# A change to a kernel

A Trainium2 kernel in Tile. Each change is traced through the code before it is run; then its result is given, and at the end why.

## The inputs

From the reference program:

~~~python
D_MODEL = 1024
BATCH = 1
SEQ = 512
DEPTH = 1
DEC_BATCH = 8
DEC_SEQ = 1
PAST_LEN = 4096
PAGE_SIZE = 128
POOL_WINDOWS = (2, 4, 8, 16)
N_POOL_GROUPS = len(POOL_WINDOWS)
POOL_GROUP_DIM = D_MODEL // 8
POOL_DIM = N_POOL_GROUPS * POOL_GROUP_DIM
POOL_STATE = max(POOL_WINDOWS) - 1
SSD_HEAD_DIM = 64
SSD_HEADS = D_MODEL // SSD_HEAD_DIM
SSD_DIM = SSD_HEADS * SSD_HEAD_DIM
SSD_GROUPS = 2
SSD_STATE = 128
SSD_CONV = 4
SSD_CHUNK = 128
CONV_DIM = SSD_DIM + 2 * SSD_GROUPS * SSD_STATE
MIX_DIM = POOL_DIM + SSD_DIM
IN_DIM = POOL_DIM + SSD_DIM + CONV_DIM + SSD_HEADS
FFN_DIM = 2816
EPS = 1e-6
kernel_name = "hymba_pool_ssd_macaron_step"
_drawn_inputs = setup_inputs
def setup_inputs(seed: int = 0) -> dict:
    key = jax.random.key(seed)
    ks = jax.random.split(key, 24)
    f32 = jnp.float32
    nrm = lambda k, shape, s: jax.random.normal(k, shape, f32) * s
    gain = lambda k, shape: 1.0 + 0.05 * jax.random.normal(k, shape, f32)
    dt0 = jnp.exp(jax.random.uniform(ks[13], (DEPTH, SSD_HEADS), f32,
                                     np.log(1e-3).astype(np.float32), np.log(1e-1).astype(np.float32)))
    return {
        "x_prompt": nrm(ks[0], (BATCH, SEQ, D_MODEL), 1.0),
        "x_sample": nrm(ks[1], (DEC_BATCH, DEC_SEQ, D_MODEL), 1.0),
        "state_pool": nrm(ks[2], (DEPTH, DEC_BATCH, POOL_STATE, POOL_DIM), 1.0),
        "state_conv": nrm(ks[3], (DEPTH, DEC_BATCH, SSD_CONV - 1, CONV_DIM), 1.0),
        "state_ssm": nrm(ks[4], (DEPTH, DEC_BATCH, SSD_HEADS, SSD_HEAD_DIM, SSD_STATE), 0.1),
        "ffn1_norm": gain(ks[5], (DEPTH, D_MODEL)),
        "ffn1_w_gate": nrm(ks[6], (DEPTH, D_MODEL, FFN_DIM), D_MODEL ** -0.5),
        "ffn1_w_up": nrm(ks[7], (DEPTH, D_MODEL, FFN_DIM), D_MODEL ** -0.5),
        "ffn1_w_down": nrm(ks[8], (DEPTH, FFN_DIM, D_MODEL), FFN_DIM ** -0.5),
        "mix_norm": gain(ks[9], (DEPTH, D_MODEL)),
        "w_in": nrm(ks[10], (DEPTH, D_MODEL, IN_DIM), D_MODEL ** -0.5),
        "w_pool": nrm(ks[11], (DEPTH, N_POOL_GROUPS, POOL_GROUP_DIM, POOL_GROUP_DIM), POOL_GROUP_DIM ** -0.5),
        "pool_scale": gain(ks[12], (DEPTH, POOL_DIM)),
        "conv_w": nrm(ks[14], (DEPTH, SSD_CONV, CONV_DIM), SSD_CONV ** -0.5),
        "conv_b": nrm(ks[15], (DEPTH, CONV_DIM), 0.01),
        "dt_bias": dt0 + jnp.log(-jnp.expm1(-dt0)),
        "a_log": jnp.log(jax.random.uniform(ks[16], (DEPTH, SSD_HEADS), f32, 1.0, 16.0)),
        "d_skip": gain(ks[17], (DEPTH, SSD_HEADS)),
        "ssd_norm": gain(ks[18], (DEPTH, SSD_DIM)),
        "w_out": nrm(ks[19], (DEPTH, MIX_DIM, D_MODEL), MIX_DIM ** -0.5),
        "ffn2_norm": gain(ks[20], (DEPTH, D_MODEL)),
        "ffn2_w_gate": nrm(ks[21], (DEPTH, D_MODEL, FFN_DIM), D_MODEL ** -0.5),
        "ffn2_w_up": nrm(ks[22], (DEPTH, D_MODEL, FFN_DIM), D_MODEL ** -0.5),
        "ffn2_w_down": nrm(ks[23], (DEPTH, FFN_DIM, D_MODEL), FFN_DIM ** -0.5),
        "final_norm": gain(jax.random.fold_in(key, 99), (D_MODEL,)),
    }
def setup_inputs(seed=0):
    import zlib
    import numpy as np
    out = dict(_drawn_inputs(seed))
    spreads = {}
    factors = {'pool_scale': 3.169, 'conv_b': 3.067, 'd_skip': 2.942, 'ffn2_norm': 3.977}
    for name, (base, spread) in spreads.items():
        noise = np.random.default_rng([zlib.crc32(name.encode()), seed]).standard_normal(out[name].shape)
        drawn = base * np.exp(spread * noise) if base else spread * noise
        out[name] = __import__('jax').numpy.asarray(drawn.astype(out[name].dtype))
    for name, factor in factors.items():
        out[name] = (out[name] * factor).astype(out[name].dtype)
    return out
~~~

## The kernel

This version passes the check below. Parts that the changes do not touch are left out, as marked.

~~~python
# ... lines 1 to 3 stand in the diff
import concourse.tile as tile
from concourse import mybir
from concourse._compat import with_exitstack
F32 = mybir.dt.float32
F32R = mybir.dt.float32r
AF = mybir.ActivationFunctionType
ALU = mybir.AluOpType
PSUM = bass.MemoryType.PSUM
DRAM = bass.MemoryType.DRAM
P = 128
D = 1024
SEQ = 512
NS = 8
NT = SEQ + NS
HB = NT // 2
HALVES = (slice(0, HB), slice(HB, NT))
KD = D // P
FFN = 2816
KF = FFN // P
EPS = 1e-6
NH = 16
CH = 128
NC = SEQ // CH
WINDOWS = (2, 4, 8, 16)
# ... lines 28 to 33 stand in the diff
CONV_PLAN = (
    "b0 b1 d0 b2 b3 x0 x1 v0 d1 x2 x3 d2 X0 p0 y0 c0 A0 p1 x4 m0 x5 B0 c1 p2 m1 A1 x6 c2 A2 B1 x7 X1 m2 A3"
)
GATE_PLAN = (
    "z0 B2 A4 z1 B3 p3 z2 B4 s2 z3 c3 A5 s2 z4 m3 B5 s2 A6 z5 e0 s2 G0 z6 A7 z7 B6 s2 o0 H0 s2 o1 B7 s2 o2 s2 G1 "
    "o3 g0 g1 H1 g2 g3"
# ... lines 40 to 44 left out
LP = SAMPLE_P + 16 * NS
# ... lines 46 to 51 left out
NVEC = _o
@with_exitstack
def tile_trunk_step(ctx: ExitStack, tc: tile.TileContext, ins: dict, outs: dict):
    nc = tc.nc
    def pool(name, side, **kw):
        return tc.alloc_tile_pool(name=name, bufs=1, side=side, reuse_waits="tile", **kw)
# ... lines 58 to 64 stand in the diff
        return ps[0].tile([P, 512], F32, tag="ps", name=name)
    vx = act.tile([P, NVEC + KD * NT], F32, tag="h", name="h")
    vec = vx[:, :NVEC]
    h = vx[:, NVEC:].rearrange("p (d t) -> p d t", d=KD)
    def v(name, i, n=P):
        return vec[:n, VEC[name] + i : VEC[name] + i + 1]
    ones = cst.tile([P, P], F32, tag="ones", name="ones")
# ... lines 72 to 74 left out
    def queued(*ins):
        stack = ExitStack()
        for i in ins:
            stack.enter_context(tc.issue_after(i))
        return stack
    def raw_pair(name):
        return wp.tile([P, 2, 1024], F32, tag="raw", bufs=2, name=f"raw_{name}")
    half, ends, added = [], [], []
    def raw_tile(name):
        if not half:
# ... lines 85 to 92 stand in the diff
        cast = nc.scalar.copy(h, src)
        with queued(*then):
            low = nc.vector.tensor_tensor(out=l, in0=src, in1=h.bitcast(F32), op=ALU.subtract)
        ends[:] = cast.ins, low.ins
        return hi, lo
    def load_unit(src, n, name, then=()):
        raw = raw_tile(name)[:, :n]
        nc.sync.dma_start(out=raw, in_=src)
        return split(raw, n, name, wp, 3, ("whi", "wlo"), then)
    def mm3(ps, whi, wlo, xhi, xlo, start, stop, pin=False, **kw):
        first = nc.tensor.matmul(ps, whi, xhi, start=start, stop=False, **kw)
        if pin:
            tc.keep_in_program_order(first)
        nc.tensor.matmul(ps, whi, xlo, start=False, stop=False, **kw)
        nc.tensor.matmul(ps, wlo, xhi, start=False, stop=stop, **kw)
    def ws(w, k, m=P):
        return w[:, k * m : (k + 1) * m]
# ... lines 110 to 116 left out
    def prep(nx, norm, d, hs, name):
        xh, xl, acc, _ = nx
        g = v(norm, d)
        nc.scalar.activation(out=xh[:, d, hs], in_=h[:, d, hs], func=AF.Copy, scale=g)
        nc.vector.scalar_tensor_tensor(out=xl[:, d, hs], in0=h[:, d, hs], scalar=g, in1=xh[:, d, hs].bitcast(F32),
                                       op0=ALU.mult, op1=ALU.subtract)
        sumsq(acc, d, hs, name)
    def sumsq(acc, d, hs, name):
        n = hs.stop - hs.start
        if d == 0:
            nc.scalar.activation(out=acc[:, hs], in_=h[:, d, hs], func=AF.Square)
        else:
# ... lines 129 to 139 stand in the diff
    def rstd(r, acc, hs, width, name, pin=False):
        ps = bank(f"psr_{name}")[:, : hs.stop - hs.start]
        for k, sq in enumerate(acc):
            mm = nc.tensor.matmul(ps, ones, sq, start=k == 0, stop=k == len(acc) - 1)
            if pin:
# ... lines 145 to 147 left out
        return root.ins, recip.ins
    def rstds(nx, name, pin=False):
        for b, hs in enumerate(HALVES):
            ends = rstd(nx[3], [nx[2][:, hs]], hs, D, f"{name}{b}", pin)
        return ends
# ... lines 153 to 188 stand in the diff
        def plain_load(self, f, j=None, us=(0, 1), queue=nc.sync):
            if f not in self.raw:
                self.raw[f] = raw_pair(f"{self.i}_{f}")
            src = ins[f"w{self.i}gu"]
            for u in us:
                if j is None:
                    nc.sync.dma_start(out=self.raw[f][:, u], in_=src[2 * f + u])
# ... lines 196 to 199 left out
        def plain(self, f, xg, j, us=(0, 1), pin=False):
            for u in us:
# ... lines 202 to 204 left out
                        bs = [ps[0].tile([P, 512], F32, tag="A", bufs=2, name=f"{n}{b}") for b in range(2)]
                    else:
                        t = ps[0].tile([P, 2, 512], F32, tag="BE", bufs=2, name=n)
                        bs = [t[:, 0], t[:, 1], t]
                    self.banks[f, u] = bs
                for q in range(2):
                    for b, slot in enumerate(((0, 1), (3, 2))):
                        mm = nc.tensor.matmul(self.banks[f, u][b][:, :HB], ws(self.raw[f][:, u], j + 4 * q),
                                              xg[:, slot[q]], start=j == q == 0, stop=j == 3 and q == 1,
                                              skip_group_check=True)
                        if pin and q == b == 0:
# ... lines 216 to 223 stand in the diff
                else:
# ... lines 225 to 257 stand in the diff
                queue.dma_start(out=s1[:, 0], in_=src[2 * f][:, :512])
                queue.dma_start(out=s1[:, 1], in_=src[2 * f + 1][:, 512:])
# ... lines 260 to 280 stand in the diff
                self.load(f, *self.behind.get(f, ((), (), False)))
                n = f"{self.i}_{f}"
                self.A[f] = ps[0].tile([P, 512], F32, tag="A", bufs=2, name=f"A{n}")
                self.BE[f] = ps[0].tile([P, 2, 512], F32, tag="BE", bufs=2, name=f"BE{n}")
                self.ac[f] = [self.wx.tile([P, 2, HB], F32, tag="ac", bufs=3, name=f"ac{n}_{q}") for q in range(2)]
            if p != 1 and 4 not in self.w[f]:
                self.quarter(f, self.held[f])
# ... lines 288 to 297 stand in the diff
            if keep is not None:
                nc.scalar.copy(keep, out[:, :HB])
# ... lines 300 to 318 stand in the diff
                hi = lo + n
                last = hi == KF
                for f in range(self.direct if c == 0 else lo + 1, hi if last else hi + 1):
                    self.step(f)
                if last:
                    self.product(KF - 1, 4)
                    with tc.high_priority():
                        self.close(KF - 1)
                    wd = before()
                else:
                    self.product(hi + 1, 1)
                    self.product(hi, 4)
                    self.close(hi)
                if last and wd is not None:
                    self.down_by_half(c, lo, last_chunk, wd)
                else:
                    self.down(c, lo, hi, last_chunk if last else None)
                lo = hi
# ... lines 337 to 348 left out
        def down(self, c, lo, hi, after):
            n = hi - lo
            banks, units = {}, {}
            def part(d, ks):
                if d not in units:
                    units[d] = load_unit(ins[f"w{self.i}d"][d, :, lo * P : hi * P], n * P, f"{self.i}d{d}_{c}")
                    banks[d] = ps[0].tile([P, 2, 512], F32, tag="BE", bufs=2, name=f"dn{self.i}_{d}_{c}")
                wh, wl = units[d]
                for b in range(2):
                    for k in ks:
# ... lines 359 to 365 stand in the diff
                                               op1=ALU.mult)
                if after is None:
                    nc.vector.tensor_tensor(out=hd, in0=t, in1=hd, op=ALU.add)
                    return
                for b, hs in enumerate(HALVES):
                    nc.vector.tensor_tensor(out=h[:, d, hs], in0=t[:, b], in1=h[:, d, hs], op=ALU.add)
                    after(d, b, hs)
            first = 0
            if after is not None:
                part(0, range(n - 1))
                part(1, range(n - 1))
                part(0, range(n - 1, n))
                done(0)
                part(1, range(n - 1, n))
                done(1)
                first = 2
            for d in range(first, KD):
                self.state_steps(c, d)
                part(d, range(n))
                if d == KD - 1 and self.i == 2 and c == 1:
                    self.behind[hi + 2] = (), tuple(ends), False
                done(d)
        def down_by_half(self, c, lo, after, wd):
            n = KF - lo
            banks, units = {}, []
            for d in range(KD):
                self.state_steps(c, d)
                src, name = ins[f"w{self.i}d"][d, :, lo * P :], f"{self.i}d{d}_{c}"
                raw = raw_tile(name)[:, : n * P]
                nc.sync.dma_start(out=raw, in_=src)
                if d < 4:
                    home = (wp, 3, ("whi", "wlo")) if d < 2 else (self.wx, 2, ("shi", "slo"))
                    units.append(split(raw, n * P, name, *home))
                    continue
                hi, lw = (wd.tile([P, n * P], F32R, tag=t, bufs=KD - 4, name=f"{t}_{name}") for t in ("dhi", "dlo"))
# ... lines 401 to 403 left out
            def part(d, b, ks):
                if (d, b) not in banks:
                    if b == 0 and d in (2, 3):
                        banks[d, b] = bank(f"dh{self.i}_{d}{b}")
                    elif d % 2:
                        banks[d, b] = ps[0].tile([P, 512], F32, tag="A", bufs=2, name=f"dh{self.i}_{d}{b}")
                    else:
                        t = ps[0].tile([P, 2, 512], F32, tag="BE", bufs=2, name=f"dh{self.i}_{d}{b}")
                        banks[d, b] = t[:, 0]
                wh, wl = units[d]
                for k in ks:
                    g = self.g[lo + k]
                    mm3(banks[d, b][:, :HB], ws(wh, k), ws(wl, k), g[:, 0, b], g[:, 1, b], k == 0, k == n - 1,
                        pin=b == 1 and k == 0 and d != 1)
            def done(d, b):
                hs = HALVES[b]
                t = self.wx.tile([P, 2, HB], F32, tag="tg", bufs=2, name=f"th{self.i}_{d}{b}")[:, 0]
# ... lines 421 to 424 left out
            for d in range(3):
                part(d, 0, range(n - 1))
            for b in range(2):
                for d in range(KD):
                    part(d, b, range(n - 1, n) if b == 0 and d < 3 else range(n))
                    done(d, b)
    def ffn_psum(name):
# ... lines 432 to 441 stand in the diff
    def x_load(d):
        q = slice(NVEC + d * NT if d else 0, NVEC + (d + 1) * NT)
        nc.sync.dma_start(out=vx[:, q], in_=ins["x"][:, q])
    for j in range(KD // 2):
        x_load(j)
        ffn1.plain_load(0, j, (0,), nc.sync if j else nc.scalar)
        ffn1.plain_load(0, j, (1,))
# ... lines 449 to 458 stand in the diff
                root, recip = ffn1.scales(pin=True)
        ffn1.plain(0, xg1[j], j, (0,), pin=last)
        ffn1.plain(0, xg1[j], j, (1,))
# ... lines 462 to 468 stand in the diff
            ffn1.keep(0, (0, 1))
        with queued(root):
            late.pop(0)()
        with queued(root, recip):
            late.pop()()
    for j in range(KD // 2):
        ffn1.plain(1, xg1[j], j, (1,))
    with tc.high_priority():
        ffn1.keep(1, (0,))
    with tc.high_priority():
        ffn1.behind[2] = ((ffn1.plain_out(0),),) * 2 + (True,)
    ffn1.plain_out(1)
    nx2, xa = [], []
    def before1():
        xt1.release()
        xa.append(pool("xa", "left"))
    def after1(d, b, hs):
# ... lines 486 to 495 stand in the diff
        ffn_psum("ppf2")
# ... lines 497 to 502 stand in the diff
            with tc.high_priority():
# ... lines 504 to 510 stand in the diff
        f2["ffn"].plain(0, f2[j], j)
        last = j == KD // 2 - 1
# ... lines 513 to 519 stand in the diff
    ps[0] = tc.alloc_tile_pool(name="ppm", bufs=8, space=PSUM, reuse_waits="tile")
    mixer(tc, ins, outs, dict(locals()))
    f2["xg"].release()
    xa[0].release()
    g2 = f2["ffn"].gp = pool("g2", "left")
    f2["st"] = pool("st2", "left")
    f2["ffn"].states = f2["states"](f2["st"])
# ... lines 527 to 531 left out
    last = act.tile([P, NT], F32, tag="acc", name="acc_last")
    res = []
    def before2():
        f2["xt"].release()
        f2["hg"] = pool("hg", "right")
        res.append(f2["hg"].tile([P, KD, NT], F32, tag="hg", name="hg"))
        res.append(f2["hg"].tile([P, NT], F32, tag="rl", name="r_last"))
        return f2["hg"]
    todo, late = [], []
    def after2(d, b, hs):
        hg = res[0]
# ... lines 543 to 546 left out
        if b and d >= KD - 2:
            late.append(tmp.tile([P, HB], F32, tag="ta", name=f"sq_last{d}"))
# ... lines 549 to 559 left out
    def finish(b, sqs):
        hs, hg, rl = HALVES[b], *res
        ps = bank(f"psl{b}")
        for k, sq in enumerate(sqs):
# ... lines 564 to 570 left out
        def out(d, n):
            tc.keep_in_program_order(
                nc.vector.tensor_tensor(out=hg[:, d : d + n, hs], in0=hg[:, d : d + n, hs],
                                        in1=rl[:, hs].unsqueeze(1).to_broadcast([P, n, HB]), op=ALU.mult))
            nc.sync.dma_start(out=outs["y"][:, d : d + n, hs], in_=hg[:, d : d + n, hs])
        todo.extend([lambda q=q: inverse(q) for q in quarters])
# ... lines 577 to 583 stand in the diff
    cst, act, wp, tmp, dr, pool = (e[x] for x in ("cst", "act", "wp", "tmp", "dr", "pool"))
    ones, queued, squared = e["ones"], e["queued"], tuple(e["added"])
    bank, load_unit, mm3, ws, v, rstd, rstds, vec, h, nx2, raw_tile, open_f2, fin, fill = (
        e[x] for x in ("bank", "load_unit", "mm3", "ws", "v", "rstd", "rstds", "vec", "h", "nx2", "raw_tile",
                       "open_f2", "fin", "fill"))
# ... lines 589 to 603 stand in the diff
    sconv = mp.tile([P, 12, NS, 3], F32, tag="sconv", name="sconv")
    nc.sync.dma_start(out=sconv, in_=ins["state_conv"])
    X = mp.tile([P, NX, NT], F32, tag="X", name="X")
    BC = mp.tile([P, 4, NT], F32, tag="BC", name="BC")
    npp = mp.tile([P, 4, PAST], F32, tag="npp", name="npp")
    ncp = mp.tile([P, 12, 3], F32, tag="ncp", name="ncp")
    def inproj(src, name):
        wh, wl = load_unit(src, D, f"in{name}", squared if name == "bc1" else ())
        bs = [bank(f"in{name}{b}") for b in range(2)]
        for b, hs in enumerate(HALVES):
            for k in range(KD):
                mm3(bs[b][:, :HB], ws(wh, k), ws(wl, k), xh[:, k, hs], xl[:, k, hs], k == 0, k == KD - 1)
        return bs
    def evac(bs, buf, off, soff, sstep):
        nb = SEQ - HB
        nc.vector.tensor_tensor(out=buf[:, off : off + HB], in0=bs[0][:, :HB], in1=r[:, :HB], op=ALU.mult)
        nc.vector.tensor_tensor(out=buf[:, off + HB : off + SEQ], in0=bs[1][:, :nb], in1=r[:, HB:SEQ], op=ALU.mult)
        nc.vector.tensor_tensor(out=buf[:, soff : soff + sstep * (NS - 1) + 1 : sstep], in0=bs[1][:, nb:HB],
# ... lines 622 to 628 stand in the diff
    dtb = [bank(f"dt{b}") for b in range(2)]
    for b, hs in enumerate(HALVES):
        for k in range(KD):
            if k:
                nc.tensor.matmul(dtb[b][:NH, :HB], w48[:, k, :NH], xl[:, k, hs], start=False, stop=False)
            nc.tensor.matmul(dtb[b][:48, :HB], w48[:, k], xh[:, k, hs], start=k == 0, stop=k == KD - 1)
# ... lines 635 to 644 left out
    def token_dt():
        ps = bank("psdv")
        for c in range(NC + 1):
            n = min(CH, NT - c * CH)
            nc.tensor.matmul(ps[:n, c * NH : (c + 1) * NH], dv[:, c * CH : c * CH + n], sel, start=True, stop=True)
        v_, e_, s_, q_ = (mp.tile(shp, F32, tag=f"dt{n}", name=f"dt_{n}") for n in "vesq")
        dt = tok[:, 0]
        nc.vector.memset(v_[:, NC], 0.0)
        nc.vector.tensor_tensor(out=v_[:, :NC], in0=ps[:, : NC * NH].rearrange("p (c h) -> p c h", c=NC),
                                in1=hv[:, 0:1].to_broadcast([P, NC, NH]), op=ALU.add)
# ... lines 655 to 661 stand in the diff
        nc.vector.tensor_tensor(out=s_, in0=s_, in1=e_, op=ALU.mult)
        nc.vector.tensor_tensor(out=q_, in0=s_, in1=s_, op=ALU.mult)
        nc.vector.tensor_scalar(out=e_, in0=q_, scalar1=2.0 / 17, scalar2=None, op0=ALU.mult)
        for c in (15, 13, 11, 9, 7, 5, 3):
            nc.vector.scalar_tensor_tensor(out=e_, in0=e_, scalar=2.0 / c, in1=q_, op0=ALU.add, op1=ALU.mult)
        nc.vector.scalar_tensor_tensor(out=e_, in0=e_, scalar=2.0, in1=s_, op0=ALU.add, op1=ALU.mult)
        nc.vector.scalar_tensor_tensor(out=dt, in0=v_, scalar=0.0, in1=e_, op0=ALU.max, op1=ALU.add)
# ... lines 669 to 672 left out
        ps = bank("psacs")
# ... lines 674 to 681 left out
        ps = bank("psah")
# ... lines 683 to 686 left out
    def conv(i, bs, dst):
        U = cv[0].tile([P, LP], F32, tag="cu", bufs=6, name=f"U{i}")
        A = cv[0].tile([P, LP], F32, tag="cu", bufs=6, name=f"A{i}")
# ... lines 690 to 705 left out
    cv, held, zbox = [None], {}, []
# ... lines 707 to 714 left out
    def pooling(g):
        w = WINDOWS[g]
        bs = inproj(ins["w_in"][12 + g], f"p{g}")
        if zbox:
            spare = zbox[0][:, 4:].rearrange("p a b -> p (a b)")
            homes = [spare[:, k * LP : (k + 1) * LP] for k in range(3)]
        else:
            homes = [cv[0].tile([P, LP], F32, tag="cu", bufs=6, name=f"PU{g}")]
# ... lines 723 to 728 left out
        while step < w:
# ... lines 730 to 733 left out
            lo = 2 * step - 1
            nc.gpsimd.tensor_tensor(out=nxt[:, lo:LP], in0=cur[:, lo:LP], in1=cur[:, lo - step : LP - step], op=ALU.add)
            cur, step = nxt, 2 * step
        first = slice(PAST, PAST + w - 1)
# ... lines 738 to 742 left out
        def centre():
# ... lines 744 to 746 left out
            for q, t in ((slice(PAST, PAST + SEQ), slice(0, SEQ)), (sx, slice(SEQ, NT))):
                nc.scalar.copy(catp[:, 0, g, t], cur[:, q])
                low = nc.vector.tensor_tensor(out=catp[:, 1, g, t], in0=cur[:, q], in1=catp[:, 0, g, t].bitcast(F32),
# ... lines 750 to 764 left out
    sbc = mp.tile([P, 2, NS], F32, tag="sbc", name="sbc")
    junk = act.tile([P, NT], F32, tag="acc", name="junk")[:, :P]
    scr_bc = dr.tile([NS, 512], F32, name="scr_bc")
    def rows_bc(b, a, g):
        return scr_bc.rearrange("b (a g n) -> b a g n", a=2, g=2)[b, a, g].unsqueeze(0).to_broadcast([P, P])
    def sample_decay():
        for j in range(2):
# ... lines 772 to 778 stand in the diff
    def sample_bc():
        bcs = bank("bcs")
        for j in range(4):
            nc.tensor.transpose(bcs[:NS, j * P : (j + 1) * P], BC[:, j, SEQ:NT], ident)
        bct = mp.tile([NS, 512], F32, tag="h0", bufs=4, name="bct")
        nc.scalar.copy(bct, bcs[:NS, :])
# ... lines 785 to 789 left out
    def sample_x(g):
        gs = slice(4 * g, 4 * g + 4)
# ... lines 792 to 803 left out
    def sample_y(g):
        gs = slice(4 * g, 4 * g + 4)
# ... lines 806 to 835 left out
    pair = {}
# ... lines 837 to 878 left out
        pair[c, g] = bt, xdt, xw, G, E, cd
# ... lines 880 to 907 left out
    def zproj(j):
        if not zbox:
            zbox.append(cv[0].tile([P, NX, NT], F32, tag="zs", name="zs"))
# ... lines 911 to 925 left out
    def gate(g):
        zs = zbox[0]
        gs = slice(4 * g, 4 * g + 4)
# ... lines 929 to 953 left out
        for _ in range(n):
# ... lines 955 to 1044 left out
def kernel(**inputs):
# ... lines 1046 to 1049 left out
    ins = {n[3:]: nc.dram_tensor(n, a.shape, mybir.dt.from_np(a.dtype), kind="ExternalInput").ap()
# ... lines 1051 to 1070 left out
~~~

## The check

Each version is built for the chip and then run in the instruction-level simulator with its race detector on. The run must end, and the outputs must be finite and agree with the reference within bounds. A version can fail by a data race, a semaphore race, a deadlock, NaN or inf, wrong values, a read of memory that it has not written, or a refusal by the build. The simulator fills memory that was never written with NaN and refuses most reads of bytes that still belong to an earlier tile. Tile gives a tile its slot at its first write; tiles of one tag take their slots in the order in which the code first writes them, while other ready work may be reordered; a deadlock over slots is found when the kernel is built. The race detector takes semaphore waits and drains, with what follows from them, as order. Queue order serves between TensorE's matmuls and transposes, except in the row-tile case below; on another engine it does not order a compute instruction's write after an earlier compute instruction's read, whatever the distance. It also counts as data races, when nothing orders them, two engines on one PSUM bank and 32-partition quadrant, reads included; two matmuls from different row tiles of one tiling mode into one bank and quadrant; and two Pool instructions in which different Q7 cores both read or both write the same 16 partitions, the cores being counted from each operand's start partition. A wait on an engine's compute instruction covers its earlier compute instructions. Most reads of SBUF or PSUM bytes last written under another tensor's name are refused, padding included.

## Change 1, to the kernel above

~~~diff
--- before.py
+++ after.py
@@ -1,3 +1,4 @@
+from collections import namedtuple
 from contextlib import ExitStack, nullcontext
 import numpy as np
 import concourse.bass as bass
@@ -28,6 +29,7 @@
 PAST = 15
 NX = 8
 CHUNKS = (8, 8, 6)
+QB = 1
 NG = 9
 ON_ACT = 4
 STATES = ((0, 1, 1, 1, 2, 1, 1, 1), (0, 1, 1, 1, 1, 0, 0, 0), (1, 0, 1, 0, 1, 0, 1, 0))
@@ -58,7 +60,7 @@
     cst = ctx.enter_context(tc.tile_pool(name="cst", bufs=1, side="left"))
     act = ctx.enter_context(tc.tile_pool(name="act", bufs=1, side="left"))
     wp = ctx.enter_context(tc.tile_pool(name="wp", bufs=3, side="right"))
-    tmp = ctx.enter_context(tc.tile_pool(name="tmp", bufs=3, side="right"))
+    tmp = ctx.enter_context(tc.tile_pool(name="tmp", bufs=2, side="right"))
     dr = ctx.enter_context(tc.tile_pool(name="dr", bufs=1, space=DRAM))
     ps = [None]
     def bank(name):
@@ -85,8 +87,14 @@
             t = raw_pair(name)
             half.extend([t[:, 1], t[:, 0]])
         return half.pop()
+    homes = []
+    def weight_homes(n, name, hp, nb, tags):
+        if hp is wp:
+            homes.insert(0, homes.pop())
+            hp, nb, tags = homes[0]
+        return tuple(hp.tile([P, 1024], F32R, tag=t, bufs=nb, name=f"{t}_{name}")[:, :n] for t in tags)
     def split(src, n, name, hp, nb, tags, then=()):
-        hi, lo = (hp.tile([P, 1024], F32R, tag=t, bufs=nb, name=f"{t}_{name}")[:, :n] for t in tags)
+        hi, lo = weight_homes(n, name, hp, nb, tags)
         h, l = hi, lo
         if len(src.shape) == 3:
             h, l = (t.rearrange("p (j c) -> p j c", j=src.shape[1]) for t in (hi, lo))
@@ -129,11 +137,13 @@
             sq = tmp.tile([P, HB], F32, tag="ta", name=f"sq_{name}_{d}")
             nc.scalar.activation(out=sq[:, :n], in_=h[:, d, hs], func=AF.Square)
             added[:] = [nc.vector.tensor_tensor(out=acc[:, hs], in0=acc[:, hs], in1=sq[:, :n], op=ALU.add).ins]
-    def squares(nx, wx, d, name):
+    def squares(nx, wx, d, name, home=None):
         if d == 0:
             nc.scalar.activation(out=nx[2], in_=h[:, d], func=AF.Square)
             return
-        sq = wx.tile([P, 2, HB], F32, tag="tg", bufs=2, name=f"sq_{name}_{d}").rearrange("p b t -> p (b t)")
+        sq = home
+        if home is None:
+            sq = wx.tile([P, 2, HB], F32, tag="tg", bufs=2, name=f"sq_{name}_{d}").rearrange("p b t -> p (b t)")
         square = nc.scalar.activation(out=sq, in_=h[:, d], func=AF.Square)
         add = nc.vector.tensor_tensor(out=nx[2], in0=nx[2], in1=sq, op=ALU.add)
         return square.ins, add.ins
@@ -153,36 +163,43 @@
     def new_xt(xp, name):
         return (xp.tile([P, KD // 2, 7, HB], F32R, tag="xth", name=f"xth_{name}"),
                 xp.tile([P, KD // 2, 7, HB], F32R, tag="xtl", name=f"xtl_{name}"), *stat(name))
-    def scaled(gp, nb, norm, j, name, halves=False):
-        xg = gp.tile([P, 4, HB], F32, tag="g", bufs=nb, name=f"xg_{name}{j}")
+    def scaled(cell, norm, j, name, halves=False):
+        xg = cell(f"xg_{name}{j}")
         for d, out in ((j, xg[:, 0::3]), (j + KD // 2, xg[:, 1:3])):
             hd = h[:, d].rearrange("p (b t) -> p b t", b=2)
             for s in (slice(0, 1), slice(1, 2)) if halves else (slice(0, 2),):
                 nc.scalar.activation(out=out[:, s], in_=hd[:, s], func=AF.Copy, scale=v(norm, d))
         return xg
-    def prep_pair(nx, gp, nb, xg, j, name, late=None):
-        xth, xtl, _, _ = nx
-        xd = gp.tile([P, 4, HB], F32, tag="g", bufs=nb, name=f"xd_{name}{j}")
+    def sums4(xg, xd):
         nc.vector.tensor_tensor(out=xd[:, 0:2], in0=xg[:, 0::2], in1=xg[:, 3:4].to_broadcast([P, 2, HB]),
                                 op=ALU.subtract)
         nc.vector.scalar_tensor_tensor(out=xd[:, 2], in0=xd[:, 1], scalar=-1.0, in1=xg[:, 0], op0=ALU.mult,
                                        op1=ALU.subtract)
-        last = nc.vector.scalar_tensor_tensor(out=xd[:, 3], in0=xd[:, 2], scalar=-1.0, in1=xg[:, 1], op0=ALU.mult,
+        return nc.vector.scalar_tensor_tensor(out=xd[:, 3], in0=xd[:, 2], scalar=-1.0, in1=xg[:, 1], op0=ALU.mult,
                                               op1=ALU.subtract)
+    def part(hi, lo, s):
+        cast = nc.scalar.copy(hi, s)
+        low = nc.vector.tensor_tensor(out=lo, in0=s, in1=hi.bitcast(F32), op=ALU.subtract)
+        return cast.ins, low.ins
+    def prep_pair(nx, cell, xg, j, name, late=None):
+        xth, xtl, _, _ = nx
+        xd = cell(f"xd_{name}{j}")
+        last = sums4(xg, xd)
         def parts(s, t):
-            cast = nc.scalar.copy(xth[:, j, t], s)
-            low = nc.vector.tensor_tensor(out=xtl[:, j, t], in0=s, in1=xth[:, j, t].bitcast(F32), op=ALU.subtract)
-            return cast.ins, low.ins
+            return part(xth[:, j, t], xtl[:, j, t], s)
         parts(xg[:, 0:3], slice(0, 3))
         if late is not None:
             late.append(lambda: parts(xd, slice(3, 7)))
             return None
         return last.ins, *parts(xd, slice(3, 7))
+    Down = namedtuple("Down", "c d")
     class Ffn:
         def __init__(self, nx, i, wx, gp, direct):
             self.nx, self.i, self.wx, self.gp, self.direct = nx, i, wx, gp, direct
             self.states = None
-            self.held = {CHUNKS[0] + 1: None, CHUNKS[0] + CHUNKS[1] + 1: None}
+            self.folded = CHUNKS[0] + CHUNKS[1] if i == 1 else 0
+            self.held = {} if self.folded else {CHUNKS[0] + 1: None, CHUNKS[0] + CHUNKS[1] + 1: None}
+            self.raws, self.gs, self.few = {}, {}, []
             self.w, self.A, self.BE, self.ac, self.g, self.tg, self.raw, self.banks, self.behind, self.plain_kept = (
                 {} for _ in range(10)
             )
@@ -216,8 +233,8 @@
                             tc.keep_in_program_order(mm)
         def keep(self, f, us):
             for u in us:
-                tag, n = (("tg", 2), ("ac", 3))[u]
-                t = self.plain_kept[f, u] = self.wx.tile([P, 2, HB], F32, tag=tag, bufs=n, name=f"{tag}{self.i}_{f}")
+                t = self.plain_kept[f, u] = self.gate_home(f) if u == 0 else self.wx.tile(
+                    [P, 2, HB], F32, tag="ac", bufs=3, name=f"ac{self.i}_{f}")
                 bs = self.banks[f, u]
                 if len(bs) == 3:
                     copied = nc.scalar.copy(t, bs[2][:, :, :HB])
@@ -225,33 +242,79 @@
                     for b in range(2):
                         copied = nc.scalar.copy(t[:, b], bs[b][:, :HB])
             return copied.ins
+        def gate_home(self, f):
+            if not self.folded:
+                return self.wx.tile([P, 2, HB], F32, tag="tg", bufs=2, name=f"tg{self.i}_{f}")
+            if f % 2 == 0:
+                self.pair = self.wx.tile([P, 4, HB], F32, tag="gq", name=f"gq{self.i}_{f}")
+            return self.pair[:, 1:3] if f % 2 else self.pair[:, 0::3]
+        def new_gs(self, name):
+            return self.gp.tile([P, 2, 7, HB], F32R, tag="gs", bufs=4, name=name)
+        def cells(self, name):
+            t = self.new_gs(name).rearrange("p a s t -> p (a s) t")
+            return [t[:, 4 * k : 4 * k + 4] for k in (2, 1, 0)]
+        def keep_g(self, f, tg):
+            if f >= self.folded:
+                if self.folded:
+                    if not self.few:
+                        self.few = self.cells(f"g{self.i}_{f}")
+                    g = self.few.pop().rearrange("p (a b) t -> p a b t", a=2)
+                else:
+                    g = self.gp.tile([P, 2, 2, HB], F32R, tag="g", bufs=NG, name=f"g{self.i}_{f}")
+                self.g[f] = g
+                part(g[:, 0], g[:, 1], tg)
+                return
+            self.g[f] = tg
+            if f % 2:
+                gs = self.gs[f // 2] = self.new_gs(f"gs{f}")
+                xg, xd = self.pair, self.nx[2].rearrange("p (b t) -> p b t", b=2)
+                nc.vector.tensor_tensor(out=xd, in0=xg[:, 0::2], in1=xg[:, 3:4].to_broadcast([P, 2, HB]),
+                                        op=ALU.subtract)
+                nc.vector.scalar_tensor_tensor(out=xg[:, 3], in0=xd[:, 1], scalar=-1.0, in1=xg[:, 0], op0=ALU.mult,
+                                               op1=ALU.subtract)
+                part(gs[:, 0, 0:3], gs[:, 1, 0:3], xg[:, 0:3])
+                part(gs[:, 0, 3:5], gs[:, 1, 3:5], xd)
+                nc.vector.scalar_tensor_tensor(out=xg[:, 2], in0=xg[:, 3], scalar=-1.0, in1=xg[:, 1], op0=ALU.mult,
+                                               op1=ALU.subtract)
+                part(gs[:, 0, 5:7], gs[:, 1, 5:7], xg[:, 2:4])
         def plain_out(self, f):
             tg = self.plain_kept[f, 0]
-            g = self.g[f] = self.gp.tile([P, 2, 2, HB], F32R, tag="g", bufs=NG, name=f"g{self.i}_{f}")
             scaled = nc.vector.tensor_tensor(out=tg, in0=tg, in1=self.nx[3].rearrange("p (b t) -> p b t", b=2),
                                              op=ALU.mult)
             nc.scalar.activation(out=tg, in_=tg, func=AF.Silu)
             up = self.plain_kept[f, 1] if (f, 1) in self.plain_kept else self.banks[f, 1][2][:, :, :HB]
             nc.vector.scalar_tensor_tensor(out=tg, in0=up, scalar=-1.0, in1=tg, op0=ALU.mult, op1=ALU.mult)
-            nc.scalar.copy(g[:, 0], tg)
-            nc.vector.tensor_tensor(out=g[:, 1], in0=tg, in1=g[:, 0].bitcast(F32), op=ALU.subtract)
+            self.keep_g(f, tg)
             return scaled.ins
         def load(self, f, first, then, by_dma):
             i, wx, src = self.i, self.wx, ins[f"w{self.i}gu"]
             n = f"{i}_{f}"
             raw = raw_pair(n)
-            nc.sync.dma_start(out=raw[:, 0], in_=src[2 * f])
-            nc.sync.dma_start(out=raw[:, 1], in_=src[2 * f + 1])
+            if isinstance(f, int):
+                nc.sync.dma_start(out=raw[:, 0], in_=src[2 * f])
+                nc.sync.dma_start(out=raw[:, 1], in_=src[2 * f + 1])
+            else:
+                for u in range(2):
+                    lo = f.c * CHUNKS[0]
+                    nc.sync.dma_start(out=raw[:, u], in_=ins[f"w{i}d"][2 * f.d + u, :, lo * P : (lo + 8) * P])
             with queued(*first):
                 d1 = split(raw[:, 0], 1024, f"{n}a", wp, 3, ("whi", "wlo"))
             with queued(*then, *(ends if by_dma and i == 1 else ())):
                 self.sums(f, n, src, raw, d1, by_dma)
         def sums(self, f, n, src, raw, d1, by_dma):
             i, wx = self.i, self.wx
-            s1 = wx.tile([P, 2, 512], F32, tag="sw", bufs=2, name=f"s1_{n}")
-            s2 = wx.tile([P, 2, 512], F32, tag="sw", bufs=2, name=f"s2_{n}")
-            up0 = raw[:, 1, :512].unsqueeze(1).to_broadcast([P, 2, 512])
-            diag = bass.AP(up0.tensor, up0.offset - 1024, [up0.ap[0], (1536, 2), up0.ap[2]])
+            nb, tags = 2, ("shi", "slo")
+            s1 = wx.tile([P, 2, 512], F32, tag="sw", bufs=nb, name=f"s1_{n}")
+            s2 = wx.tile([P, 2, 512], F32, tag="sw", bufs=nb, name=f"s2_{n}")
+            if isinstance(f, int):
+                halves = [raw[:, u].rearrange("p (q c) -> p q c", q=2) for u in range(2)]
+                up0 = halves[1][:, 0].unsqueeze(1).to_broadcast([P, 2, 512])
+                diag = bass.AP(up0.tensor, up0.offset - 1024, [up0.ap[0], (1536, 2), up0.ap[2]])
+            else:
+                halves = [raw[:, u].rearrange("p (j q c) -> p q j c", q=2, c=P) for u in range(2)]
+                up0 = halves[1][:, 0].unsqueeze(1).to_broadcast([P, 2, 4, P])
+                diag = bass.AP(up0.tensor, up0.offset - 1024, [up0.ap[0], (1024 + P, 2), *up0.ap[2:]])
+                s1, s2 = (t.rearrange("p q (j c) -> p q j c", j=4) for t in (s1, s2))
             if by_dma:
                 low = src[2 * f + 1][:, :512].unsqueeze(1).to_broadcast([P, 2, 512])
                 queue = nc.sync if i == 1 else nc.gpsimd
@@ -260,21 +323,33 @@
                 nc.gpsimd.dma_start(out=s1, in_=low, accum_op=ALU.add)
             else:
                 nc.vector.tensor_tensor(out=s1, in0=diag, in1=up0, op=ALU.add)
-            nc.vector.tensor_tensor(out=s2[:, 0], in0=s1[:, 1], in1=raw[:, 0, :512], op=ALU.add)
-            nc.vector.tensor_tensor(out=s2[:, 1], in0=s2[:, 0], in1=raw[:, 0, 512:], op=ALU.add)
+            nc.vector.tensor_tensor(out=s2[:, 0], in0=s1[:, 1], in1=halves[0][:, 0], op=ALU.add)
+            nc.vector.tensor_tensor(out=s2[:, 1], in0=s2[:, 0], in1=halves[0][:, 1], op=ALU.add)
+            s1, s2 = (t.rearrange("p q c -> p (q c)" if len(t.shape) == 3 else "p q j c -> p (q j c)") for t in (s1, s2))
             with tc.high_priority() if by_dma else nullcontext():
-                e1 = split(s1.rearrange("p q c -> p (q c)"), 1024, f"{n}c", wx, 2, ("shi", "slo"))
-            e2 = split(s2.rearrange("p q c -> p (q c)"), 1024, f"{n}d", wx, 2, ("shi", "slo"))
+                e1 = split(s1, 1024, f"{n}c", wx, 2, tags)
+            e2 = split(s2, 1024, f"{n}d", wx, 2, tags)
             if f == 2:
                 self.behind[3] = tuple(ends), (), False
-            self.w[f] = {1: (d1, 0), 2: (d1, 4), 7: (e1, 0), 5: (e1, 4), 6: (e2, 0), 3: (e2, 4)}
+            first, second = (range(4), range(4, 8)) if isinstance(f, int) else (range(0, 8, 2), range(1, 8, 2))
+            self.w[f] = {1: (d1, first), 2: (d1, second), 7: (e1, range(4)), 5: (e1, range(4, 8)), 6: (e2, range(4)),
+                         3: (e2, range(4, 8))}
             if f in self.held:
                 self.held[f] = self.gp.tile([P, 512], F32, tag="held", name=f"held{n}")
                 nc.scalar.copy(self.held[f], raw[:, 1, 512:])
             else:
-                self.quarter(f, raw[:, 1, 512:])
+                self.quarter(f, halves[1][:, 1])
         def quarter(self, f, src):
-            self.w[f][4] = split(src, 512, f"{self.i}_{f}b", wp, 3, ("whi", "wlo")), 0
+            n = f"{self.i}_{f}b"
+            if self.folded:
+                hi, lo = (self.wx.tile([P, 512], F32R, tag=t, bufs=QB, name=f"{t}_{n}") for t in ("qhi", "qlo"))
+                h, l = hi, lo
+                if len(src.shape) == 3:
+                    h, l = (t.rearrange("p (j c) -> p j c", j=4) for t in (hi, lo))
+                part(h, l, src)
+                self.w[f][4] = (hi, lo), range(4)
+                return
+            self.w[f][4] = split(src, 512, n, wp, 3, ("whi", "wlo")), range(4)
         def product(self, f, p):
             js = range(KD // 2)
             if f not in self.A:
@@ -288,10 +363,14 @@
             slot, dst, opens = {1: (0, 0, True), 2: (1, 1, True), 5: (3, 2, True), 6: (5, 0, False),
                                 3: (2, 2, False), 7: (4, 0, False), 4: (6, 0, False)}[p]
             out = self.A[f] if dst == 0 else self.BE[f][:, dst - 1]
-            (whi, wlo), k0 = self.w[f][p]
+            (whi, wlo), k = self.w[f][p]
             xth, xtl = self.nx[:2]
             for j in js:
-                mm3(out[:, :HB], ws(whi, k0 + j), ws(wlo, k0 + j), xth[:, j, slot], xtl[:, j, slot], opens and j == 0,
+                if isinstance(f, int):
+                    x = xth[:, j, slot], xtl[:, j, slot]
+                else:
+                    x = (self.gs[f.c * CHUNKS[0] // 2 + j][:, q, {5: 6, 6: 5}.get(slot, slot)] for q in range(2))
+                mm3(out[:, :HB], ws(whi, k[j]), ws(wlo, k[j]), *x, opens and j == 0,
                     j == KD // 2 - 1, pin=j == 0 and (f, p) in ((2, 7), (3, 1)), skip_group_check=True)
             a, c = self.ac[f]
             keep = {1: a[:, 0], 6: a[:, 1], 7: c[:, 0], 5: c[:, 1]}.get(p)
@@ -300,19 +379,58 @@
             if p == 7:
                 nc.vector.tensor_tensor(out=c[:, 0], in0=c[:, 0], in1=c[:, 1], op=ALU.add)
         def gates(self, f):
-            tg = self.tg[f] = self.wx.tile([P, 2, HB], F32, tag="tg", bufs=2, name=f"tg{self.i}_{f}")
+            if not isinstance(f, int):
+                td = self.nx[2].rearrange("p (b t) -> p b t", b=2)
+                r = self.nx[3].rearrange("p (b t) -> p b t", b=2)
+                hd = h[:, 2 * f.d].rearrange("p (b t) -> p b t", b=2)
+                a, c = self.ac[f]
+                nc.vector.tensor_tensor(out=td, in0=self.BE[f][:, :, :HB], in1=a, op=ALU.add)
+                nc.vector.scalar_tensor_tensor(out=td, in0=td, scalar=-0.5, in1=r, op0=ALU.mult, op1=ALU.mult)
+                nc.vector.tensor_tensor(out=hd, in0=td, in1=hd, op=ALU.add)
+                nc.vector.scalar_tensor_tensor(out=c[:, 1], in0=c[:, 0], scalar=0.5, in1=r[:, 1], op0=ALU.mult,
+                                               op1=ALU.mult)
+                return
+            tg = self.tg[f] = self.gate_home(f)
             nc.vector.tensor_tensor(out=tg, in0=self.BE[f][:, :, :HB], in1=self.ac[f][0], op=ALU.add)
             nc.vector.tensor_tensor(out=tg, in0=tg, in1=self.nx[3].rearrange("p (b t) -> p b t", b=2), op=ALU.mult)
             nc.scalar.activation(out=tg, in_=tg, func=AF.Silu)
             nc.vector.tensor_tensor(out=tg[:, 1], in0=self.ac[f][1][:, 0], in1=tg[:, 1], op=ALU.mult)
         def close(self, f):
+            if not isinstance(f, int):
+                r = self.nx[3].rearrange("p (b t) -> p b t", b=2)
+                hd = h[:, 2 * f.d + 1].rearrange("p (b t) -> p b t", b=2)
+                c = self.ac[f][1]
+                nc.vector.scalar_tensor_tensor(out=c[:, 0], in0=self.A[f][:, :HB], scalar=0.5, in1=r[:, 0],
+                                               op0=ALU.mult, op1=ALU.mult)
+                nc.vector.tensor_tensor(out=hd, in0=c, in1=hd, op=ALU.add)
+                return
             tg = self.tg[f]
             nc.vector.tensor_tensor(out=tg[:, 0], in0=self.A[f][:, :HB], in1=tg[:, 0], op=ALU.mult)
-            g = self.g[f] = self.gp.tile([P, 2, 2, HB], F32R, tag="g", bufs=NG, name=f"g{self.i}_{f}")
-            nc.scalar.copy(g[:, 0], tg)
-            nc.vector.tensor_tensor(out=g[:, 1], in0=tg, in1=g[:, 0].bitcast(F32), op=ALU.subtract)
+            self.keep_g(f, tg)
         def scales(self, pin=False):
             return rstds(self.nx, f"f{self.i}", pin)
+        def stream(self, before, last_chunk):
+            tiles = []
+            for f in range(self.direct, KF):
+                tiles.append(f)
+                if f and f <= self.folded and f % CHUNKS[0] == 0:
+                    tiles.extend(Down(f // CHUNKS[0] - 1, d) for d in range(KD // 2))
+            prev = None
+            for t in tiles:
+                self.product(t, 1)
+                if prev is not None:
+                    self.product(prev, 4)
+                    self.close(prev)
+                for p in (2, 5, 6, 3, 7) if t in (2, KF - 1) else (5, 6, 3, 7, 2):
+                    self.product(t, p)
+                self.gates(t)
+                prev = t
+            self.product(KF - 1, 4)
+            with tc.high_priority():
+                self.close(KF - 1)
+            before()
+            homes.append((self.wx, 2, ("shi", "slo")))
+            self.down(len(CHUNKS) - 1, self.folded, KF, last_chunk)
         def rest(self, before, last_chunk):
             lo = 0
             for c, n in enumerate(CHUNKS):
@@ -359,7 +477,8 @@
                         g = self.g[lo + k]
                         mm3(banks[d][:, b, :HB], ws(wh, k), ws(wl, k), g[:, 0, b], g[:, 1, b], k == 0, k == n - 1)
             def done(d):
-                t = self.wx.tile([P, 2, HB], F32, tag="tg", bufs=2, name=f"td{self.i}_{d}_{c}")
+                tag, nb = ("ac", 3) if self.folded else ("tg", 2)
+                t = self.wx.tile([P, 2, HB], F32, tag=tag, bufs=nb, name=f"td{self.i}_{d}_{c}")
                 hd = h[:, d].rearrange("p (b t) -> p b t", b=2)
                 nc.vector.scalar_tensor_tensor(out=t, in0=banks[d][:, :, :HB], scalar=-0.5,
                                                in1=self.nx[3].rearrange("p (b t) -> p b t", b=2), op0=ALU.mult,
@@ -432,10 +551,15 @@
         ps[0] = tc.alloc_tile_pool(name=name, bufs=2, space=PSUM, reuse_waits="tile")
     xt1 = pool("xt1", "left")
     wx1, g1 = pool("wx1", "right"), pool("g1", "right")
+    homes[:] = [(wx1, 2, ("whi", "wlo"))]
     ffn_psum("ppf1")
     nx1 = new_xt(xt1, "f1")
     ffn1 = Ffn(nx1, 1, wx1, g1, 2)
     xg1, late = [], []
+    room = [*ffn1.cells("x2"), *ffn1.cells("x1"), *ffn1.cells("x0")]
+    sqs = [t.bitcast(F32).rearrange("p (a b) t -> p a (b t)", a=2) for t in ffn1.cells("sq")[:1]][0]
+    def cell1(name):
+        return room.pop().bitcast(F32)
     warm = bank("warm")
     for _ in range(8):
         nc.tensor.matmul(warm[:, :P], ones, ones, start=True, stop=True)
@@ -449,10 +573,10 @@
         x_load(j + KD // 2)
         ffn1.plain_load(1, j, (0,))
         with tc.high_priority():
-            xg1.append(scaled(g1, NG, "ffn1_norm", j, "f1", not j))
+            xg1.append(scaled(cell1, "ffn1_norm", j, "f1", not j))
         with tc.high_priority() if j else nullcontext():
             for d in (j, j + KD // 2):
-                squared = squares(nx1, wx1, d, "f1")
+                squared = squares(nx1, wx1, d, "f1", sqs[:, d % 4 % 2])
         last = j == KD // 2 - 1
         if last:
             with tc.high_priority():
@@ -462,7 +586,7 @@
         ffn1.plain(1, xg1[j], j, (0,))
         for k in ((0,), (1,), (), (2, 3))[j]:
             with queued(*squared) if k == 2 else nullcontext():
-                prep_pair(nx1, g1, NG, xg1[k], k, "f1", late if k > 1 else None)
+                prep_pair(nx1, cell1, xg1[k], k, "f1", late if k > 1 else None)
     ffn1.plain_load(1, us=(1,))
     with tc.high_priority():
         with queued(root):
@@ -486,10 +610,12 @@
         if not nx2:
             nx2.append(new_x(xa[0], "mx"))
         prep(nx2[0], "mix_norm", d, hs, f"mx{d}{b}")
-    ffn1.rest(before1, after1)
+    ffn1.stream(before1, after1)
     g1.release()
     wx1.release()
     ps[0].release()
+    w3 = pool("w3", "right")
+    homes[:] = [(w3, 3, ("whi", "wlo"))]
     f2 = {}
     def open_f2():
         ps[0].release()
@@ -497,6 +623,8 @@
         f2["wx"], f2["xt"] = pool("wx2", "right"), pool("xt2", "right")
         f2["xg"] = pool("xg2", "right")
         f2["ffn"] = Ffn(new_xt(f2["xt"], "f2"), 2, f2["wx"], None, 1)
+    def cell2(name):
+        return f2["xg"].tile([P, 4, HB], F32, tag="g", bufs=4, name=name)
     def fin(d, b, hs):
         nx = f2["ffn"].nx
         if b:
@@ -504,7 +632,7 @@
                 squares(nx, f2["wx"], d, "f2")
         j = d - KD // 2
         if j >= 0 and b:
-            f2[j] = scaled(f2["xg"], 4, "ffn2_norm", j, "f2")
+            f2[j] = scaled(cell2, "ffn2_norm", j, "f2")
     def fill(j):
         if not j:
             f2["ffn"].plain_load(0)
@@ -513,7 +641,7 @@
         if last:
             with tc.high_priority():
                 f2["ffn"].keep(0, (0,))
-        f2["ends"] = prep_pair(f2["ffn"].nx, f2["xg"], 4, f2[j], j, "f2")
+        f2["ends"] = prep_pair(f2["ffn"].nx, cell2, f2[j], j, "f2")
         if last:
             with tc.high_priority(), tc.issue_after(f2["ends"][1]):
                 f2["copied"] = f2["ffn"].keep(0, (1,))
@@ -577,7 +705,7 @@
         spans = [(1, 2), (3, 2), (5, 2), (7, 1)] if b else [(2, 2), (4, 2), (6, 2)]
         todo.extend([lambda s=s: out(*s) for s in [(0, 2 - b), *spans]])
     f2["ffn"].rest(before2, after2)
-    for p in (ps[0], f2["st"], g2, f2["hg"], f2["wx"]):
+    for p in (ps[0], f2["st"], g2, f2["hg"], f2["wx"], w3):
         p.release()
 def mixer(tc, ins, outs, e):
     nc = tc.nc
@@ -589,15 +717,15 @@
     xh, xl, _, r = nx2[0]
     xa = e["xa"][0]
     mp = pool("mx", "right")
-    ident = cst.tile([P, P], F32, tag="ident", name="ident")
+    ident = mp.tile([P, P], F32, tag="ident", name="ident")
     nc.sync.dma_start(out=ident, in_=ins["ident"])
-    tri = cst.tile([P, P], F32, tag="tri", name="tri")
+    tri = mp.tile([P, P], F32, tag="tri", name="tri")
     nc.sync.dma_start(out=tri, in_=ins["tri"])
-    sel = cst.tile([48, NH], F32, tag="sel", name="sel")
+    sel = mp.tile([48, NH], F32, tag="sel", name="sel")
     nc.sync.dma_start(out=sel, in_=ins["sel"])
-    rcnt = cst.tile([P, PAST], F32, tag="rcnt", name="rcnt")
+    rcnt = mp.tile([P, PAST], F32, tag="rcnt", name="rcnt")
     nc.sync.dma_start(out=rcnt, in_=ins["rcnt"])
-    hv = cst.tile([P, 2, NH], F32, tag="hv", name="hv")
+    hv = mp.tile([P, 2, NH], F32, tag="hv", name="hv")
     nc.sync.dma_start(out=hv, in_=ins["hv"])
     spool = mp.tile([P, 4, NS, PAST], F32, tag="spool", name="spool")
     nc.sync.dma_start(out=spool, in_=ins["state_pool"])
@@ -622,7 +750,7 @@
                                 in1=r[:, SEQ:NT], op=ALU.mult)
     wdt = raw_tile("dt")[:, : KD * NH].rearrange("p (k h) -> p k h", k=KD)
     nc.sync.dma_start(out=wdt, in_=ins["w_dt"])
-    w48 = wp.tile([P, 1024], F32R, tag="whi", name="w48")[:, : KD * 48].rearrange("p (k h) -> p k h", k=KD)
+    w48 = e["weight_homes"](1024, "w48", wp, 3, ("whi", "wlo"))[0][:, : KD * 48].rearrange("p (k h) -> p k h", k=KD)
     nc.gpsimd.memset(w48.bitcast(F32), 0.0)
     nc.scalar.copy(w48[:, :, :NH], wdt)
     nc.vector.tensor_tensor(out=w48[:, :, 32:48], in0=wdt, in1=w48[:, :, :NH].bitcast(F32), op=ALU.subtract)
@@ -655,7 +783,7 @@
         nc.vector.tensor_tensor(out=v_[:NS, NC], in0=ps[:NS, NC * NH : (NC + 1) * NH], in1=hv[:NS, 0], op=ALU.add)
         nc.scalar.activation(out=e_, in_=v_, func=AF.Abs)
         nc.scalar.activation(out=e_, in_=e_, func=AF.Exp, scale=-1.0)
-        am = cst.tile([P, NH], F32, tag="am", name="am")
+        am = mp.tile([P, NH], F32, tag="am", name="am")
         tc.keep_in_program_order(nc.scalar.activation(out=am, in_=hv[:, 1], func=AF.Exp))
         nc.vector.tensor_scalar(out=s_, in0=e_, scalar1=2.0, scalar2=None, op0=ALU.add)
         nc.vector.reciprocal(out=s_, in_=s_)
@@ -772,7 +900,7 @@
             nc.sync.dma_start(
                 out=sdt[64 * j : 64 * j + 64],
                 in_=scr_dt.rearrange("(q j) t -> j q t", j=2)[j].unsqueeze(0).to_broadcast([64, NX, NS]))
-        aexp = cst.tile([P, NX], F32, tag="aexp", name="aexp")
+        aexp = mp.tile([P, NX], F32, tag="aexp", name="aexp")
         tc.keep_in_program_order(nc.scalar.activation(out=aexp, in_=vec[:, VEC["a_log"] : VEC["a_log"] + NX], func=AF.Exp))
         nc.vector.tensor_tensor(out=sdec, in0=sdt, in1=aexp.unsqueeze(2).to_broadcast([P, NX, NS]), op=ALU.mult)
         nc.scalar.activation(out=sdec, in_=sdec, func=AF.Exp, scale=-1.0)
~~~

### Trace

1. Hunks in diff order.
- Constants: `namedtuple`, `QB = 1`; `tmp` drops to `bufs=2` (tag "ta").
- `weight_homes`: "whi"/"wlo" tiles leave `wp` for a rotating `homes` list: `wx1` (2 slots), later `w3` (3 slots).
- `squares` takes `home`; `scaled` and `prep_pair` take `cell`; `part`, `sums4`, `Down`, `folded` (16 for FFN 1) are new.
- `gate_home` (tag "gq", one slot), `new_gs` (tag "gs", 4 slots, [P,2,7,260] F32R), `cells`, `keep_g`.
- `load`, `sums`, `quarter` ("qhi"/"qlo", one slot), `product`, `gates`, `close` gain a `Down` branch.
- `stream` replaces `rest` for FFN 1; `done` uses "ac".
- Setup: `room`, `sqs`, `cell1`, `cell2`, `w3`.
- Mixer constants move from `cst` to `mp`; `w48` comes from `weight_homes`.

2. Does "gs" fit the prologue? Calls: x2, x1, x0, sq, four tiles for four slots. `cells` returns k = 2, 1, 0, so `room.pop()` yields x0 cells 0, 1, 2, then x1, then x2. Pops: j=0 xg0, xd0; j=1 xg1 (x0 full), xd1; j=2 xg2; j=3 xg3, xd2, xd3. Eight of nine cells, rows up to 11 of 14. `sqs` is cell k=2 of "sq", two halves of 520; `d % 4 % 2` picks the same half for j and j+4, a write after read inside one tile that Tile tracks. All four tiles are written and read out in the prologue.

3. Does "gs" fit the stream? gs1 (`plain_out(1)`), gs3, gs5, gs7 follow, each needing one prologue tile to be finished. `tiles` is 2..8, Down(0,0..3), 9..16, Down(1,0..3), 17..21. `close(7)` comes after `product(8, 1)`, so gs[0..3] exist before Down(0,0). gs9 is written in `close(9)`, after `product(10, 1)`; the last reader of gs[0] is `product(Down(0,3), 4)`, issued after `product(9, 1)`, which is earlier. gs[4..7] take the four slots. `close(16)` opens `few` after `product(Down(1,0), 1)`: a fifth tile, whose slot frees only when `product(Down(1,3), 4)` has read gs[4].

4. Can that wait close a cycle? `part(g16)` waits for Down(1,3). It reads `self.pair` ("gq" of f=16); the next "gq" is f=18, after all Downs, and f=17 writes `pair[:, 1:3]`, other columns. PSUM A[16] is freed by the multiply in `close`, BE[16] by `gates`; neither depends on `part`. No other "gs" tile is first written between g16 and Down(1,3), and other ready work may be reordered past the waiting copy. The delay forms no cycle over slots. `close(19)` opens the second `few` tile in gs[5]'s slot; six cells serve f=16..21.

5. Small tags. "qhi" with one slot: `quarter(t)` is traced inside `product(t, 1)`, before `product(prev, 4)`, which reads the previous "qhi". `product(t, 1)` needs only d1, and `product(prev, 4)` needs nothing from the new quarter, so the write simply waits. "whi" with two slots: only d1 per tile remains, read by products 1 and 2, so two alternate. "ac" (3 slots): a(t) at product 1, c(t) at product 5; c(prev) is now read in `close(prev)`, after a(t). Live set c(prev), a(t), then c(t) in a(prev)'s slot: three suffice. PSUM "A": A[prev] and A[t], two slots. "tmp": `late` holds two "ta" tiles (d=6, 7), matching two slots; the rest of `after2` and `finish` is left out.

6. Final `down(2, 16, 22)`: `homes` is [wx whi, wx shi]; `homes.insert(0, homes.pop())` alternates shi, whi. Units 0 and 1 are live together in different tags, banks in two "BE" slots. `g` cells are written by `part` as [2,2,HB] and read as `g[:, 0, b]`. `state_steps` is left out.

7. Algebra, gate/up case. Slots: 0..2 = xg0, xg1, xg2; 3 = xg0−xg3; 4 = xg2−xg3; 5 = xg3−xg2−xg0; 6 = xg0+xg2−xg3−xg1. With `d, out`, xg0 = (low k, half 0), xg3 = (low, half 1), xg1 = (high, 0), xg2 = (high, 1).
In `keep_g`: pair[0::3] is even f (low), pair[1:3] odd f (high), the same layout. xd gives slots 3, 4. xg3 := −xd1 − xg0 is the old slot 5; xg2 := −xg3 − xg1 is the old slot 6, written after `part` read xg[:, 0:3]. gs slots 5:7 receive xg[2:4] = (old 6, old 5), and `{5: 6, 6: 5}` undoes the swap.

8. Weights, Down case. `(j q c)` with c=128, q=2: block k = 2j+q, f = lo+2j+q, so q=0 is even f, matching gs[4c+j]. `first, second` = even, odd blocks of d1. `diag`: offset −1024 is raw[0] q=0; step 1024+128 lands on raw[1] q=1. s1 = (A00+A10, A11+A10) as in the integer case; steps stay within the partition row of 2048. `by_dma` is true only for f=2 among printed lines. Row u=0 is d=2·f.d, u=1 is 2·f.d+1.

9. Signs. BE0 = P2, a0 = P1: output row 0, half 0. BE1 = P5+P3, a1 = P1+P6 = A00x0 + (A00+A10+A11)(x3−x2−x0). With P5 = (A11+A10)(x0−x3), P3 = (A00+A01+A10+A11)x2, the sum is A00x3 + A01x2: row 0, half 1, positive. c0 = P1+P6+P7+P5 with P7 = (A00+A10)(x2−x3): coefficients x0: 0; x3: −A10; x2: −A11, so minus row 1, half 1. A final = P1+P6+P7+P4: x0: −A10; x1: −A11; x2, x3: 0, so minus row 1, half 0. The stored g is negated, hence −0.5 for row 0 and +0.5 for row 1, as `gates` and `close` have. The plain `done` also multiplies by r with −0.5, consistent. a0 is copied before product 6 accumulates; in order (5,6,3,7,2) c1 is kept before product 3 adds. `opens` targets A, BE0, BE1, three separate banks.

10. Scratch `self.nx[2]`. It is the sum-of-squares accumulator, read by `scales` before `plain_out`. `keep_g` and Down's `gates` overwrite it fully before reading; accesses to one tile are ordered by Tile. `stat` is left out; `after1` first runs in the last `down`, after every scratch use. Before Down's `gates` and `close` update them, h rows are read only by `scaled` and `squares`.

11. Legality. Tensor inputs with two SBUF sources all start at partition 0; each VectorE op has at most one PSUM input. The `diag` operand has three free dims. Prologue cells write F32 through a bitcast of an F32R tile and `plain` reads them as F32 against F32 weights; the Trainium skill does not say whether a builder check covers this. `w48` creates a "wlo" tile that is never written, so it never takes a slot.

12. Space. "gs": 14·260·4 = 14,560 B ×4 = 58,240 B, against "g" 9 × 4,160 = 37,440 B, +20,800 B. Savings: whi/wlo 24,576 → 16,384 B (−8,192), plus qhi/qlo +4,096; "gq" 4,160 replaces "tg" 4,160; "held" −2,048; one "ta" −1,040; constants about −1,400. Net about +12 KiB in FFN 1. The total cannot be formed from the printed lines. Release order on the right: `w3` opens before `mp` and `wx2` and is released last.

13. Weighing. No fault certain on every schedule was found. Possible ones, in order met: a build refusal for SBUF space in FFN 1 or the unwritten "wlo" tile, then a slot deadlock around g16. The riskiest new access is `part` into g16, waiting for gs[4]; `self.product(prev, 4)` for Down(1,3) needs nothing behind it and frees the slot. The forecast is a pass.

Verdict before the run: it passes the check (chance of passing: 62 in 100).

### Result

The version passed the check.

## Why change 1 passed

A near version deadlocked:

~~~text
DeadlockException: Deadlock detected!
Tile shi_1_5d_661 (needed by I-663, InstTensorCopy from kernel.py::101) is waiting for a slot of tag 'shi' of pool 'wx1' (bufs=2); all of that tag's slots are held by shi_1_5a_648, shi_1_5c_657.
Tile qhi_1_6b_787 (needed by I-789, InstTensorCopy from kernel.py::181) is waiting for a slot of tag 'qhi' of pool 'wx1' (bufs=1); all of that tag's slots are held by qhi_1_5b_665.
Tile raw_1_8_1022 (needed by I-1023, InstDMACopy from kernel.py::294) is waiting for a slot of tag 'raw' of pool 'wp' (bufs=2); all of that tag's slots are held by raw_1_6_767, raw_1_7_900.
[cut]
~~~

From that version to this one:

~~~diff
--- before.py
+++ after.py
@@ -88,9 +88,9 @@
             half.extend([t[:, 1], t[:, 0]])
         return half.pop()
-    third = []
+    homes = []
     def weight_homes(n, name, hp, nb, tags):
         if hp is wp:
-            third.insert(0, third.pop())
-            hp, nb, tags = third[0] or (wp, 2, tags)
+            homes.insert(0, homes.pop())
+            hp, nb, tags = homes[0]
         return tuple(hp.tile([P, 1024], F32R, tag=t, bufs=nb, name=f"{t}_{name}")[:, :n] for t in tags)
     def split(src, n, name, hp, nb, tags, then=()):
@@ -430,4 +430,5 @@
                 self.close(KF - 1)
             before()
+            homes.append((self.wx, 2, ("shi", "slo")))
             self.down(len(CHUNKS) - 1, self.folded, KF, last_chunk)
         def rest(self, before, last_chunk):
@@ -551,5 +552,5 @@
     xt1 = pool("xt1", "left")
     wx1, g1 = pool("wx1", "right"), pool("g1", "right")
-    third[:] = [None, None, (wx1, 2, ("shi", "slo"))]
+    homes[:] = [(wx1, 2, ("whi", "wlo"))]
     ffn_psum("ppf1")
     nx1 = new_xt(xt1, "f1")
@@ -615,5 +616,5 @@
     ps[0].release()
     w3 = pool("w3", "right")
-    third[:] = [(w3, 1, ("whi", "wlo")), None, None]
+    homes[:] = [(w3, 3, ("whi", "wlo"))]
     f2 = {}
     def open_f2():
~~~

The place most open to a break is the slot count of the weight tags in FFN 1. The deciding rule comes from the code and the message. Each gate/up tile writes d1, then e1 and e2 into "shi"/"slo" with two slots. Product 5 reads e1, product 6 reads e2, and product 7 reads e1 again, so e1 and e2 are live together and fill the tag.

In the near version, `third[:] = [None, None, (wx1, 2, ("shi", "slo"))]` sent every third `wp` request into "shi". In FFN 1 the first requests are the d1 of f=2, 3, 4, 5. Of these, the rotation gives the "shi" home to f=2 and f=5. For f=5 the order is (5, 6, 3, 7, 2), so product 2 reads d1 last. The message matches this: `shi_1_5d_661` (e2) waits while `shi_1_5a_648` (d1) and `shi_1_5c_657` (e1) hold both slots. Product 7 reads e1 and accumulates into bank A after product 6, which needs e2. d1 is released by product 2, which is likely queued behind them on TensorE. The "qhi" and "raw" waits likely follow from this.

The passing version has `homes[:] = [(wx1, 2, ("whi", "wlo"))]`, so d1 never enters "shi". It adds `homes.append((self.wx, 2, ("shi", "slo")))` only after `product(KF - 1, 4)`, when no further e1 or e2 is written. A chip run: not run.

The trace in hindsight. Step 5 decided it, "only d1 per tile remains" in "whi", with step 6 on the late append; "shi" was never counted during the stream.

Step 7, "written after `part` read xg[:, 0:3]", is true of xg2; xg3 lies outside that slice.

Step 12 holds on recount. "tg 4,160" is right, and "−8,192" follows from whi and wlo going to 2 × 2 × 4,096 = 16,384 B, as stated; "constants about −1,400" recounts to 512+512+64+60+128+64+32 = 1,372 B unpadded. 

The result settles space, the unwritten "wlo" tile, the F32R bitcast and the g16 wait. Steps 5, 6, 10 and 12 rested on left-out lines.

To carry over. When a change reroutes tiles into a tag that other tiles already use, list every tile of that tag that is live at once, up to its last reader in product order, and compare the count with `bufs` for each position of the rotation.
